# A change to a kernel

A Trainium2 kernel in Tile. Each change is traced through the code before it is run; then its result is given, and at the end why.

## The inputs

From the reference program:

~~~python
D_MODEL = 1024
BATCH = 1
SEQ = 1024
DEPTH = 1
GRID_W = 64
CTX_LEN = 256
MIX_WIDTH = D_MODEL
POOL_WIDTH = MIX_WIDTH // 2
N_POOL_GROUPS = 4
POOL_GROUP_DIM = POOL_WIDTH // N_POOL_GROUPS
POOL_WINDOWS = (2, 4, 8, 16)
ATTN_WIDTH = MIX_WIDTH - POOL_WIDTH
N_HEADS = 8
HEAD_DIM = ATTN_WIDTH // N_HEADS
NA_KH = 8
NA_KW = 16
NA_QB = 16
NA_KB = 32
NA_NCB = GRID_W // NA_QB
D_FF = 4 * D_MODEL
N_MOD = 6
EPS = 1e-6
kernel_name = 'hybrid_pool_natten_dit_block'
_drawn_inputs = setup_inputs
def setup_inputs(seed: int = 0) -> dict:
    key = jax.random.key(seed)
    ks = jax.random.split(key, 17)
    D = D_MODEL
    nrm = jax.random.normal
    return {
        'x': nrm(ks[0], (BATCH, SEQ, D), jnp.float32),
        'c': nrm(ks[1], (BATCH, D), jnp.float32),
        'ctx': nrm(ks[2], (BATCH, CTX_LEN, D), jnp.float32),
        'c_ctx': nrm(ks[3], (D,), jnp.float32),
        'w_mod': nrm(ks[4], (DEPTH, D, N_MOD * D), jnp.float32) * (0.5 * D ** -0.5),
        'b_mod': nrm(ks[5], (DEPTH, N_MOD * D), jnp.float32) * 0.02,
        'g_pre_mix': 1.0 + 0.1 * nrm(ks[6], (DEPTH, D), jnp.float32),
        'g_post_mix': 1.0 + 0.1 * nrm(ks[7], (DEPTH, D), jnp.float32),
        'g_pre_mlp': 1.0 + 0.1 * nrm(ks[8], (DEPTH, D), jnp.float32),
        'g_post_mlp': 1.0 + 0.1 * nrm(ks[9], (DEPTH, D), jnp.float32),
        'w_in': nrm(ks[10], (DEPTH, D, POOL_WIDTH + 3 * ATTN_WIDTH), jnp.float32) * D ** -0.5,
        'pool_w': nrm(ks[11], (DEPTH, N_POOL_GROUPS, POOL_GROUP_DIM, POOL_GROUP_DIM), jnp.float32) * POOL_GROUP_DIM ** -0.5,
        'pool_scale': 1.0 + 0.1 * nrm(ks[12], (DEPTH, POOL_WIDTH), jnp.float32),
        'rpb': 0.1 * nrm(ks[13], (DEPTH, N_HEADS, 2 * NA_KH - 1, 2 * NA_KW - 1), jnp.float32),
        'w_out': nrm(ks[14], (DEPTH, MIX_WIDTH, D), jnp.float32) * MIX_WIDTH ** -0.5,
        'w_mlp_in': nrm(ks[15], (DEPTH, D, D_FF), jnp.float32) * D ** -0.5,
        'w_mlp_out': nrm(ks[16], (DEPTH, D_FF, D), jnp.float32) * D_FF ** -0.5,
    }
def setup_inputs(seed=0):
    import zlib
    import numpy as np
    out = dict(_drawn_inputs(seed))
    spreads = {}
    factors = {'rpb': 8.0}
    for name, (base, spread) in spreads.items():
        noise = np.random.default_rng([zlib.crc32(name.encode()), seed]).standard_normal(out[name].shape)
        drawn = base * np.exp(spread * noise) if base else spread * noise
        out[name] = __import__('jax').numpy.asarray(drawn.astype(out[name].dtype))
    for name, factor in factors.items():
        out[name] = (out[name] * factor).astype(out[name].dtype)
    return out
~~~

## The kernel

This version passes the check below. Parts that the changes do not touch are left out, as marked.

~~~python
from contextlib import ExitStack, contextmanager
import numpy as np
import concourse.bass as bass
import concourse.tile as tile
from concourse import mybir
from concourse.masks import make_identity
from concourse._compat import with_exitstack
F32 = mybir.dt.float32
F32R = mybir.dt.float32r
AF = mybir.ActivationFunctionType
ALU = mybir.AluOpType
PSUM = bass.MemoryType.PSUM
DRAM = bass.MemoryType.DRAM
P = 128
D = 1024
KT = D // P
SEQ = 1024
NT = SEQ // P
CTX = 256
GW = 64
NH = 8
HD = 64
KH, KW = 8, 16
ROWS = SEQ // GW
DFF = 4096
EPS = 1e-6
WINDOWS = (2, 4, 8, 16)
BIG = 3.0e38
QR, QC = 16, 8
NM = GW // QC
NLOC = 3 * P
NKEY = NLOC + CTX
TR, TC = 31, 31
ULEN = QR * TC - 7
def _mask_table():
    m = np.zeros((P, 2, 3, QR, QC), np.float32)
    kr, kc = np.arange(QR)[:, None], np.arange(QC)[None, :]
    for q in range(P):
        r, c = QR - 1 - q // QC, QC - 1 - q % QC
        rs = min(max(r - KH // 2, 0), ROWS - KH)
        for i in range(3):
            rel = QC * (i - 1) + kc - c
            row = (kr >= rs) & (kr < rs + KH) & (kc >= 0)
            m[q, 0, i] = np.where(row, 0.0, BIG)
            m[q, 1, i] = np.where(row & (rel >= -(KW // 2)) & (rel < KW // 2), 0.0, BIG)
    return m.reshape(P, 2 * NLOC)
def _edge_table():
    e = np.zeros((len(WINDOWS), 16), np.float32)
    for g, w in enumerate(WINDOWS):
        lo, hi = w // 2, w - 1 - w // 2
        for i in range(lo):
            e[g, i] = 1.0 / (i + hi + 1)
        for i in range(hi):
            t = SEQ - hi + i
            e[g, 8 + i] = 1.0 / (SEQ - (t - lo))
    return e.reshape(1, -1)
def _pick_table():
    e = np.zeros((P, 4), np.float32)
    for w in range(2):
        for v in range(2):
            e[32 * w + v, 2 * w + v] = e[64 + 32 * w + v, 2 * w + v] = 1.0
    return e
@with_exitstack
def hybrid_block(ctx, tc, x, ctx_in, w_mod, b_mod, gp1, gp2, w_in, pool_w, rpb, w_out, w1, w2, vectors,
                 mask, edge, out):
    nc = tc.nc
    sub, mul, add = ALU.subtract, ALU.mult, ALU.add
    const = ctx.enter_context(tc.tile_pool(name="const", bufs=1))
    wraw = ctx.enter_context(tc.tile_pool(name="wraw", bufs=4))
    whl = ctx.enter_context(tc.tile_pool(name="whl", bufs=8))
    act = ctx.enter_context(tc.tile_pool(name="act", bufs=33))
    small = ctx.enter_context(tc.tile_pool(name="small", bufs=1))
    dram = ctx.enter_context(tc.tile_pool(name="dram", bufs=1, space=DRAM))
    def cst(name, shape, dt=F32):
        return const.tile(shape, dt, tag=name, name=name)
    def sm(name, n, bufs=1):
        return small.tile([P, n], F32, tag=name.split("_")[0], name=name, bufs=bufs)
    def page(name, dt=F32):
        return act.tile([P, 1024], dt, tag="pg", name=name)
    @contextmanager
    def in_order(*engines):
        block = nc.cur_bb
        n = len(block.bb.instructions)
        last = {}
        yield last
        assert nc.cur_bb is block
        for i in block.bb.instructions[n:]:
            if i.engine in engines:
                if i.engine in last:
                    tc.add_manual_dep(i, last[i.engine].name,
                                      mybir.DependencyInfo(mybir.DependencyClass.NoSync, mybir.DependencyReason.DATA),
                                      reason="order")
                last[i.engine] = i
    tiles = lambda a: a.rearrange("(r m c) d -> m r c d", r=QR, m=NM)
    xg, og = tiles(x), tiles(out)
# ... lines 96 to 100 left out
    nc.vector.memset(nhalf, -0.5)
    def mean_square(junk, src, ms):
        nc.scalar.activation(junk, src, AF.Square, scale=D ** -0.5, accum_out=ms)
    def rsqrt_of(name, ms, more=None):
        v = sm(f"v{name}", 1, 4)
        if more is None:
            nc.vector.tensor_scalar_add(v, ms, EPS)
        else:
            nc.vector.scalar_tensor_tensor(v, ms, EPS, more, add, add)
        r = sm(f"r{name}", 1, 4)
        nc.gpsimd.tensor_tensor(r, v, nhalf, ALU.pow)
        return r
    def split(src, hi, lo):
        nc.scalar.copy(hi, src)
        nc.vector.tensor_tensor(lo, src, hi.bitcast(F32), sub)
    def load(name, src):
        raw = wraw.tile([P, 1024], F32, tag="raw", name=f"{name}w")
        nc.sync.dma_start(raw.rearrange("p (a b) -> p a b", b=src.shape[-1]), src)
        return raw
    def high_low(name, raw):
        hi = whl.tile([P, 1024], F32R, tag="hl", name=f"{name}h")
        lo = whl.tile([P, 1024], F32R, tag="hl", name=f"{name}l")
        split(raw, hi, lo)
        return hi, lo
    def weights(name, src):
        return high_low(name, load(name, src))
    def pair(w, kk, c0, n):
        return w[2 * kk * P : (2 * kk + 2) * P, c0 : c0 + n].rearrange("(a p) f -> p a f", p=P)
    def wk(w, k, lo, c, n):
        return w[k // 2][lo][:, (k % 2) * 512 + c : (k % 2) * 512 + c + n]
    def three(ps, ahi, alo, bhi, blo, first, last, more=False):
        nc.tensor.matmul(ps, ahi, bhi, start=first, stop=False, skip_group_check=more)
        nc.tensor.matmul(ps, ahi, blo, start=False, stop=False, skip_group_check=more)
        nc.tensor.matmul(ps, alo, bhi, start=False, stop=last, skip_group_check=more)
    def modulated(tmp, name, src, scale, shift, hi, lo, n, on_act=False):
        h = tmp.tile([P, 512], F32, tag="t", name=f"{name}t")
        if on_act:
            nc.scalar.activation(h[:, :n], src, AF.Identity, bias=shift, scale=scale)
            nc.scalar.copy(hi, h[:, :n])
        else:
            nc.scalar.activation(hi, src, AF.Identity, bias=shift, scale=scale)
            nc.vector.tensor_scalar(h[:, :n], src, scale, shift, mul, add)
        nc.vector.tensor_tensor(lo, h[:, :n], hi.bitcast(F32), sub)
    def mod_sum(name, c, alloc, sT):
        acc = alloc(f"acc{name}")
        nc.gpsimd.memset(acc, 0.0)
        nc.gpsimd.dma_start(acc[0:1, :], b_mod[c * D : (c + 1) * D].rearrange("(o d) -> o d", o=1))
        yield acc
        for k in range(KT):
            w = load(f"wm{name}_{k}", w_mod[k * P : (k + 1) * P, c * D : (c + 1) * D])
            nc.vector.scalar_tensor_tensor(acc, w, sT[:, k : k + 1], acc, mul, add)
            yield acc
    def mod_gate(name, acc, gp, bank):
        g = load(f"gp{name}", gp.rearrange("(o d) -> o d", o=1).to_broadcast([P, D]).rearrange("p (a b) -> p a b", a=2))
        for h in range(2):
            hs = slice(h * 512, (h + 1) * 512)
            ps = bank(f"pg{name}{h}")
            nc.tensor.matmul(ps, ones, acc[:, hs], start=True, stop=True)
            nc.vector.tensor_tensor(acc[:, hs], ps, g[:, hs], mul)
    def mod_column(name, acc, bank):
        ps = bank(f"pc{name}")
        for k in range(KT):
            nc.tensor.matmul(ps[:, k : k + 1], acc[:, k * P : (k + 1) * P], ones[:, 0:1], start=True, stop=True)
        return ps[:, :KT]
    sx = cst("sx", [P, KT])
    a2, s2 = cst("a2", [P, KT]), cst("s2", [P, KT])
    with tc.tile_pool(name="ps1", bufs=8, space=PSUM) as ps1, tc.tile_pool(name="tmp1", bufs=3) as tmp:
        def bank(name):
            return ps1.tile([P, 512], F32, tag="mm", name=name)
        def once(name, shape):
            return tmp.tile(shape, F32, tag=name, name=name, bufs=1)
        ET = mybir.EngineType
        startup = ExitStack()
        last = startup.enter_context(in_order(ET.PE, ET.Activation, ET.DVE, ET.SP))
# ... lines 175 to 177 left out
        g1c, g2c, pscol, pck = cols[:, 32:40], cols[:, 40:48], cols[:, 48:52], cols[:, 52:56]
        def token_tile(name, src):
            t = page(name)
            nc.sync.dma_start(t, src)
            return t
        def mod_load(q, kh, w):
            src = w_mod[:, w * D + q * 256 : w * D + (q + 1) * 256].rearrange("(h k p) f -> h p k f", p=P, h=2)
            t = page(f"wm{q}_{kh}_{w}")
            nc.sync.dma_start(t.rearrange("p (k f) -> p k f", k=4), src[kh])
            return t
# ... lines 188 to 204 left out
        def normalise(name, pages):
            jk = page(f"jk{name}")
            rs = []
            for i, t in enumerate(pages + [None]):
                if t is not None:
                    ms = sm(f"ms{name}_{i}", 1, 4)
                    mean_square(jk, t, ms)
                    rs.append(rsqrt_of(f"t{name}_{i}", ms))
                if i:
                    nc.vector.tensor_scalar_mul(pages[i - 1], pages[i - 1], rs[i - 1])
        def turned(name, pages, k):
            pt = bank(name)
            for i, t in enumerate(pages):
                nc.tensor.transpose(pt[:, i * P : (i + 1) * P], t[:, k * P : (k + 1) * P], ident)
            return pt
# ... lines 220 to 231 left out
        s1 = [cst(f"s1{v}", [P, KT]) for v in range(2)]
        def mod_rows(q):
            pm = bank(f"pm{q}")[:, :256]
            for k in range(KT):
                for w in range(2):
                    c = 2 * (k % 2) + w
                    o = (k % 4) * 256
                    nc.tensor.matmul(pm[32 * c : 32 * c + 32, :], sT[:, k, :], wm[q][k // 4][w][:, o : o + 256],
                                     start=(k < 2), stop=(k >= KT - 2))
            mr = tmp.tile([P, 256], F32, tag="mrow", name=f"mrow{q}", bufs=2)
            nc.scalar.copy(mr, pm)
            return mr
        def shift_scale(q, mr):
            pt = bank(f"pmt{q}")
            for j in range(2):
                nc.tensor.matmul(pt[:, 4 * j : 4 * j + 4], mr[:, j * P : (j + 1) * P], pck, start=True, stop=True)
            pv = pt[:, :8].rearrange("p (j w v) -> p w v j", w=2, v=2)
            hs = slice(2 * q, 2 * q + 2)
            for v in range(2):
                nc.vector.tensor_tensor(a1[v][:, hs], pv[:, 1, v], b_sc[:, hs], add)
                nc.vector.tensor_tensor(a1[v][:, hs], a1[v][:, hs], g1c[:, hs], mul)
                nc.vector.tensor_tensor(s1[v][:, hs], pv[:, 0, v], b_sh[:, hs], add)
        hx = [[None] * KT for _ in range(2)]
        def latent(b, k, src):
            h = page(f"hx{b}_{k}", F32R)
            modulated(tmp, f"hx{b}_{k}", src, a1[0][:, k : k + 1], s1[0][:, k : k + 1], h[:, :512], h[:, 512:], 512,
                      on_act=(b == 1))
            hx[b][k] = h
        def feature_group(ps, w, c, b, ks):
            for k in ks:
                h = hx[b][k]
                three(ps, wk(w, k, 0, c, P), wk(w, k, 1, c, P), h[:, :512], h[:, 512:], k == 0, k == KT - 1)
# ... lines 264 to 266 left out
        def quarter(q):
            wgt.append(high_low(f"wk{q}", raw_k[q]))
            return mod_rows(q)
# ... lines 270 to 302 left out
        def background(n=1):
            for _ in range(n):
                while rest:
                    try:
                        next(rest[0])
                        break
                    except StopIteration:
                        rest.pop(0)
        def mod_features(name, c, use):
            for acc in mod_sum(name, c, page, sx):
                yield
            use(mod_column(name, acc, bank))
        rest.append(mod_features("sh", 3, lambda p: nc.vector.tensor_copy(s2, p)))
        rest.append(mod_features("sc", 4, lambda p: nc.vector.scalar_tensor_tensor(a2, p, 1.0, g2c, add, mul)))
        def in_group(name, c0):
            return [weights(f"{name}{kk}", pair(w_in, kk, c0, 512)) for kk in range(KT // 2)]
        def token_group(ps, w, hk):
            for k in range(KT):
                hi, lo = hk(k)
                three(ps, hi, lo, wk(w, k, 0, 0, 512), wk(w, k, 1, 0, 512), k == 0, k == KT - 1)
# ... lines 323 to 344 left out
        for i in range(2):
# ... lines 346 to 350 left out
            for j in range(4):
                nc.tensor.transpose(pt[:, j * P : (j + 1) * P], kct[:, i, j * P : (j + 1) * P], ident)
            nc.scalar.copy(kcp.rearrange("p (j i t) -> p i j t", j=4, i=2)[:, i],
                               pt.rearrange("p (j t) -> p j t", j=4))
        kc = kcp.rearrange("p (j t) -> p j t", j=4)
        vp = [page(f"v{i}") for i in range(4)]
        for m in range(NM):
            ps = bank(f"pv{m}")
            token_group(ps, wgt, lat_tok(m // 4, m % 4))
            nc.scalar.copy(vp[m // 2][:, (m % 2) * 512 : (m % 2) * 512 + 512], ps)
            background()
        vb = [vp[m // 2][:, (m % 2) * 512 : (m % 2) * 512 + 512] for m in range(NM)]
        wgt = in_group("wu", 0)
        pwt = once("pwt", [P, 4, P])
        nc.sync.dma_start(pwt, pool_w.rearrange("g c d -> c g d"))
        edg = once("edg", [P, 4, 16])
        nc.sync.dma_start(edg, edge.rearrange("o (g e) -> o g e", g=4).to_broadcast([P, 4, 16]))
        yT, dT = [], []
        def pooled(g):
            up, w = yT[g], WINDOWS[g]
            lo, hi = w // 2, w - 1 - w // 2
            bufs = [page(f"sa{g}"), page(f"sb{g}")]
            cur, span, i = up, 1, 0
            while span < w:
                nxt = bufs[i % 2]
                i += 1
                n = SEQ - 2 * span + 1
                nc.vector.tensor_tensor(nxt[:, :n], cur[:, :n], cur[:, span : span + n], add)
                cur, span = nxt, 2 * span
            ed = tmp.tile([P, 16], F32, tag="ed", name=f"ed{g}", bufs=2)
            nc.vector.reduce_sum(ed[:, 0:1], up[:, 0 : hi + 1], axis=mybir.AxisListType.X)
            for q in range(1, lo):
                nc.vector.tensor_tensor(ed[:, q : q + 1], ed[:, q - 1 : q], up[:, hi + q : hi + q + 1], add)
            if hi:
                nc.vector.reduce_sum(ed[:, 7 + hi : 8 + hi], up[:, SEQ - 1 - lo : SEQ], axis=mybir.AxisListType.X)
            for q in range(hi - 2, -1, -1):
                t = SEQ - hi + q
                nc.vector.tensor_tensor(ed[:, 8 + q : 9 + q], ed[:, 9 + q : 10 + q], up[:, t - lo : t - lo + 1], add)
            dp = bufs[i % 2]
            nc.vector.scalar_tensor_tensor(dp[:, lo : SEQ - hi], cur[:, : SEQ - w + 1], 1.0 / w,
                                           up[:, lo : SEQ - hi], mul, sub)
            nc.vector.tensor_tensor(ed[:, :lo], ed[:, :lo], edg[:, g, :lo], mul)
            nc.vector.tensor_tensor(dp[:, :lo], ed[:, :lo], up[:, :lo], sub)
            if hi:
                nc.vector.tensor_tensor(ed[:, 8 : 8 + hi], ed[:, 8 : 8 + hi], edg[:, g, 8 : 8 + hi], mul)
                nc.vector.tensor_tensor(dp[:, SEQ - hi :], ed[:, 8 : 8 + hi], up[:, SEQ - hi :], sub)
            return dp
        def pool_out(g, dp):
            dv = dp.rearrange("p (r m c) -> p m r c", r=QR, m=NM)
            for b in range(2):
                ps = bank(f"py{g}_{b}")
                nc.tensor.matmul(ps, pwt[:, g, :], dv[:, 4 * b : 4 * b + 4], start=True, stop=True)
                nc.scalar.activation(yT[g][:, b * 512 : (b + 1) * 512], ps, AF.Identity, scale=pscol[:, g : g + 1])
        for g in range(4):
            up = page(f"u{g}")
            for b in range(2):
                ps = bank(f"pu{g}_{b}")
                feature_group(ps, wgt, g * P, b, range(KT))
                nc.scalar.copy(up.rearrange("p (r m c) -> p m r c", r=QR, m=NM)[:, 4 * b : 4 * b + 4],
                                   ps.rearrange("p (m r c) -> p m r c", m=4, r=QR))
                background()
            yT.append(up)
            dT.append(pooled(g))
            if g:
                pool_out(g - 1, dT[g - 1])
        background(99)
        wgt = in_group("wq", 512)
        qT = [[None] * 2 for _ in range(4)]
        for b in range(2):
            for j in range(4):
                ps = bank(f"pq{j}_{b}")
                feature_group(ps, wgt, j * P, b, range(KT))
                if b == 0 and j == 0:
                    pool_out(3, dT[3])
                if j % 2 == 0:
                    qp = page(f"q{b}_{j}")
                qT[j][b] = qp[:, (j % 2) * 512 : (j % 2) * 512 + 512]
                nc.scalar.activation(qT[j][b].rearrange("p (m t) -> p m t", t=P)[:, :, ::-1],
                                     ps.rearrange("p (m t) -> p m t", t=P), AF.Identity, scale=-(HD ** -0.5))
    mix = [[None] * 8 for _ in range(2)]
    with (
        tc.tile_pool(name="ps_s", bufs=2, space=PSUM) as ps_s,
        tc.tile_pool(name="ps_t", bufs=2, space=PSUM) as ps_t,
        tc.tile_pool(name="ps_o", bufs=2, space=PSUM) as ps_o,
        tc.tile_pool(name="att", bufs=1) as att,
    ):
        mskp = page("msk")[:, : 2 * NLOC]
        nc.sync.dma_start(mskp, mask)
        msk = mskp.rearrange("p (a i r c) -> p a i r c", a=2, i=3, r=QR)
        tabs = [[page(f"tab{i}{e}") for e in range(2)] for i in range(2)]
# ... lines 441 to 443 left out
        def tables(j):
            u = page(f"U{j}").rearrange("p (e t) -> p e t", e=2)
            for e in range(2):
                base = rpb.offset + (2 * j + e) * TR * TC
                nc.sync.dma_start(u[:, e, :ULEN], bass.AP(tensor=rpb.tensor, offset=base,
                                                                 ap=[[TC, QR], [1, QC], [1, ULEN]]))
            for e in range(2):
                uv = u[:, e, : QR * TC].rearrange("p (r c) -> p r c", c=TC)
                t = tabs[j % 2][e]
                for a, o in ((1, 0), (0, NKEY)):
                    for i in range(3):
                        nc.gpsimd.tensor_tensor(
                            t[:, o + i * P : o + (i + 1) * P].rearrange("p (r c) -> p r c", c=QC),
                            msk[:, a, i], uv[:, :, i * QC : (i + 1) * QC], sub)
        units = [(j, m) for j in range(4) for m in range(NM)]
        probs, least, sums, turns, outs = {}, {}, {}, {}, {}
        def scores(i):
            j, m = units[i]
            inner = 0 < m < NM - 1
            n = NKEY if inner else 4 * P
            o = 1 if m == 0 else 0
            q = qT[j][m // 4]
            cols = slice((m % 4) * P, (m % 4 + 1) * P)
            heads = [slice(e * HD, (e + 1) * HD) for e in range(2)]
            S = [ps_s.tile([P, 1024], F32, tag="S", name=f"S{j}_{m}_{e}") for e in range(2)]
            if inner:
                parts = ((128, kT[j][:, (m - 1) * P : (m + 2) * P]), (512, kc[:, j, :]))
            else:
                parts = ((0, kc[:, j, :]), (256, kT[j][:, (m + o - 1) * P : (m + o + 1) * P]))
            for c0, keys in parts:
                for e, hs in enumerate(heads):
                    nc.tensor.matmul(S[e][:, c0 : c0 + keys.shape[1]], q[hs, cols], keys[hs], start=True, stop=True)
            halves = lambda a: a.rearrange("p (a b) -> p a b", a=2)
            for e in range(2):
                t = tabs[j % 2][e]
                sp = att.tile([P, NKEY], F32, tag="sp", name=f"sp{j}_{m}_{e}", bufs=6)[:, :n]
                if inner:
                    s, bt, to = S[e][:, 128:768], t[:, :NKEY], sp
                else:
                    s, to = halves(S[e][:, 0:512]), halves(sp)
                    if o:
                        bt = halves(t[:, 2 * P : 8 * P])[:, :, P:]
                    else:
                        bt = halves(t[:, NLOC : NLOC + 512])
                nm = sm(f"nm_{i}_{e}", 1, 6)
                nc.vector.tensor_tensor_reduce(out=to, in0=s, in1=bt, scale=1.0, scalar=BIG, op0=add, op1=ALU.min,
                                               accum_out=nm)
                probs[i, e] = sp
                least[i, e] = nm
        def exps(i, e):
            su = sm(f"su_{i}_{e}", 1, 6)
            sp = probs[i, e]
            nc.scalar.activation(sp, sp, AF.Exp, bias=least[i, e], scale=-1.0, accum_out=su)
            sums[i, e] = su
        def shares(i):
            for e in range(2):
                ri = sm(f"ri_{i}_{e}", 1, 6)
                nc.vector.reciprocal(ri, sums[i, e])
                nc.vector.tensor_scalar_mul(probs[i, e], probs[i, e], ri)
        def turn(i, e):
            j, m = units[i]
            if e < 2:
                if e == 0:
                    turns[i] = [page(f"pt{i}").rearrange("p (e i t) -> p e i t", e=2, i=4), None]
                t = ps_t.tile([P, 512], F32, tag="T", name=f"T{i}_{e}")
                for c in range(4):
                    nc.tensor.transpose(t[:, c * P : (c + 1) * P], probs[i, e][:, c * P : (c + 1) * P], ident)
                nc.scalar.copy(turns[i][0][:, e], t.rearrange("p (i t) -> p i t", i=4))
            elif 0 < m < NM - 1:
                t = ps_t.tile([P, 512], F32, tag="T", name=f"T{i}_x")
                for e in range(2):
                    nc.tensor.transpose(t[:, e * P : (e + 1) * P], probs[i, e][:, 4 * P : 5 * P], ident)
                px = page(f"px{i}")[:, : 2 * P].rearrange("p (e t) -> p e t", e=2)
                nc.vector.tensor_copy(px, t[:, : 2 * P].rearrange("p (e t) -> p e t", e=2))
                turns[i][1] = px
        def values(i):
            j, m = units[i]
            b = m // 4
            if m % 4 == 0:
                outs[j, b] = ps_o.tile([P, 512], F32, tag="po", name=f"po{j}_{b}")
            po = outs[j, b]
            vc = [vcp[:, 0:512], vcp[:, 512:1024]]
            if 0 < m < NM - 1:
                vs = vb[m - 1 : m + 2] + vc
            else:
                o = 1 if m == 0 else 0
                vs = vc + vb[m + o - 1 : m + o + 1]
            pt, px = turns[i]
            for c, v in enumerate(vs):
                for e in range(2):
                    f = (2 * j + e) * HD
                    nc.tensor.matmul(po[e * HD : (e + 1) * HD, (m % 4) * P : (m % 4 + 1) * P], v[:, f : f + HD],
                                     pt[:, e, c] if c < 4 else px[:, e], start=(c == 0), stop=(c == len(vs) - 1))
            if m % 4 == 3:
                mp = page(f"mix{b}_{4 + j}", F32R)
                hi, lo = (mp[:, o : o + 512].rearrange("p (m t) -> p m t", t=P) for o in (0, 512))
                pv = po.rearrange("p (m t) -> p m t", t=P)[:, :, ::-1]
                nc.scalar.copy(hi, pv)
                nc.vector.tensor_tensor(lo, pv, hi.bitcast(F32), sub)
                mix[b][4 + j] = mp
        N = len(units)
        tables(0)
        gate1 = mod_sum("ga", 2, page, sx)
        with in_order(ET.PE, ET.Activation, ET.DVE):
            for i in range(N + 3):
                if i < N and units[i][1] == 2 and units[i][0] < 3:
                    tables(units[i][0] + 1)
                if i % 3 == 0:
                    G1 = next(gate1, None) or G1
                if i < N:
                    scores(i)
                for e in range(2):
                    if 1 < i <= N + 1:
                        turn(i - 2, e)
                    if i < N:
                        exps(i, e)
                if 0 < i <= N:
                    shares(i - 1)
                if i > 2:
                    values(i - 3)
                if 1 < i <= N + 1:
                    turn(i - 2, 2)
    with tc.tile_pool(name="ps2", bufs=8, space=PSUM) as ps2, tc.tile_pool(name="tmp2", bufs=4) as tmp:
        def bank(name):
            return ps2.tile([P, 512], F32, tag="mm", name=name)
        for g in range(4):
            for b in range(2):
                mp = page(f"mix{b}_{g}", F32R)
                split(yT[g][:, b * 512 : (b + 1) * 512], mp[:, :512], mp[:, 512:])
                mix[b][g] = mp
        mod_gate("a", G1, gp1, bank)
        order = (4, 5, 6, 0, 1, 2, 3, 7)
        ssm = [sm(f"ssm{h}", NT) for h in range(2)]
        mp1 = [page(f"mp1_{t}") for t in range(NT)]
        def out_group(h):
            wo = {kk: weights(f"wo{h}_{kk}", pair(w_out, kk, h * 512, 512)) for kk in (2, 3, 0, 1)}
            hs = slice(h * 512, (h + 1) * 512)
            for t in range(NT):
                b, i = t // 4, t % 4
                ps = bank(f"pw{h}_{t}")
                for n, k in enumerate(order):
                    mp = mix[b][k]
                    three(ps, mp[:, i * P : (i + 1) * P], mp[:, 512 + i * P : 512 + (i + 1) * P],
                          wk(wo, k, 0, 0, 512), wk(wo, k, 1, 0, 512), n == 0, n == 7)
                jk = tmp.tile([P, 512], F32, tag="t", name=f"jo{h}_{t}")
                mean_square(jk, ps, ssm[h][:, t : t + 1])
                nc.vector.tensor_tensor(mp1[t][:, hs], ps, G1[:, hs], mul)
                yield t
        for _ in out_group(0):
            pass
        x1d = [dram.tile([P, D], F32, tag=f"x1_{t}", name=f"x1_{t}") for t in range(NT)]
        tok = {}
        plain = {}
        def normal_pair(b, kp):
            f = page(f"nf{b}_{kp}")
            for o in range(2):
                k = 2 * kp + o
                pt = bank(f"px{b}_{k}")
                for i in range(4):
                    nc.tensor.transpose(pt[:, i * P : (i + 1) * P], mp1[4 * b + i][:, k * P : (k + 1) * P], ident)
                fo = f[:, o * 512 : (o + 1) * 512]
                if b and o:
                    nc.vector.tensor_scalar(fo, pt, a2[:, k : k + 1], s2[:, k : k + 1], mul, add)
                else:
                    nc.scalar.activation(fo, pt, AF.Identity, bias=s2[:, k : k + 1], scale=a2[:, k : k + 1])
            return f
        def token_part(name, kp, f):
            hi, lo = page(f"th{name}_{kp}", F32R), page(f"tl{name}_{kp}", F32R)
            split(f, hi, lo)
            tok[name, kp] = hi, lo
        def first_half():
            for kp in (0, 1, 2, 3):
                plain[0, kp] = normal_pair(0, kp)
                token_part("B11" if kp < 2 else "B21", kp % 2, plain[0, kp])
        def second_half():
            for kp in range(2):
                b11, b21 = plain[0, kp], plain[0, kp + 2]
                b12, b22 = normal_pair(1, kp), normal_pair(1, kp + 2)
                t1, t2 = page(f"t1_{kp}"), page(f"t2_{kp}")
                nc.vector.tensor_tensor(t1, b12, b11, sub)
                nc.vector.tensor_tensor(t2, b22, t1, sub)
                token_part("T2", kp, t2)
                token_part("T1", kp, t1)
                nc.vector.tensor_tensor(b12, b22, b12, sub)
                token_part("T3", kp, b12)
                token_part("B22", kp, b22)
                nc.vector.tensor_tensor(b21, b21, t2, sub)
                token_part("T4", kp, b21)
        for t in out_group(1):
            rs = rsqrt_of(f"m_{t}", ssm[0][:, t : t + 1], ssm[1][:, t : t + 1])
            xt = page(f"xr{t}")
            nc.sync.dma_start(xt, xg[t])
            nc.vector.scalar_tensor_tensor(xt, mp1[t], rs, xt, mul, add)
            nc.gpsimd.dma_start(x1d[t], xt)
            ms = sm(f"sx_{t}", 1, 2)
            mean_square(mp1[t], xt, ms)
            nc.vector.tensor_scalar_mul(mp1[t], xt, rsqrt_of(f"n_{t}", ms))
            if t == 4:
                first_half()
        NF = DFF // P
        NPAIR = NF // 2
        EARLY = 5
        hidd = [[dram.tile([P, 512], F32, tag=f"hd{b}_{f}", name=f"hd{b}_{f}") for f in range(NF)] for b in range(2)]
        def weight_parts(p, which):
            raw = []
            for kh in range(2):
                r = load(f"wa{p}_{kh}_{which[0]}", w1[kh * 512 : (kh + 1) * 512, p * 256 : (p + 1) * 256]
                         .rearrange("(a p) f -> p a f", p=P))
                raw.append(r.rearrange("p (a f) -> p a f", a=4))
            a = {(i, kh): raw[kh][:, :, i * P : (i + 1) * P] for i in range(2) for kh in range(2)}
            blocks = lambda v: v.rearrange("p (a f) -> p a f", a=4)
            made = {}
            def combined(n, x, y, op):
                made[n] = blocks(tmp.tile([P, 512], F32, tag="t", name=f"{n}_{p}"))
                nc.vector.tensor_tensor(made[n], x, y, op)
            for n in which:
                if n == "S2":
                    combined("S1", a[1, 0], a[1, 1], add)
                    combined("S2", made["S1"], a[0, 0], sub)
                elif n == "S3":
                    combined("S3", a[0, 0], a[1, 0], sub)
                elif n == "S4":
                    combined("S4", a[0, 1], made["S2"], sub)
                src = {"A11": a[0, 0], "A12": a[0, 1], "A22": a[1, 1]}.get(n)
                if src is None:
                    src = made[n]
                w = whl.tile([P, 1024], F32R, tag="hl", name=f"wp{n}_{p}")
                split(src, blocks(w[:, :512]), blocks(w[:, 512:]))
                yield w
        def product(ps, w, name, begin):
            for k in range(4):
                hi, lo = (t[:, (k % 2) * 512 : (k % 2) * 512 + 512] for t in tok[name, k // 2])
                three(ps, w[:, k * P : (k + 1) * P], w[:, 512 + k * P : 512 + (k + 1) * P], hi, lo,
                      begin and k == 0, k == 3, more=not begin)
        def part(name):
            return tmp.tile([P, 512], F32, tag="z", name=name, bufs=7)
        def squared(p, i, b, src):
            r = part(f"r{p}_{i}_{b}")
            nc.scalar.activation(r, src, AF.Relu)
            nc.scalar.activation(r, r, AF.Square)
            nc.scalar.dma_start(hidd[b][2 * p + i], r)
        early = {}
        def pair_first(p):
            x = bank(f"phx{p}")
            product(x, next(parts), "B11", True)
            s1 = part(f"s1_{p}")
            nc.scalar.copy(s1, x)
            return x, s1
        def pair_second(p, x):
            product(x, next(parts), "B21", False)
            squared(p, 0, 0, x)
        def lookahead(gens, n):
            ahead = []
            for g in gens:
                for w in g:
                    ahead.append(w)
                    if len(ahead) > n:
                        yield ahead.pop(0)
            yield from ahead
        def sequence():
            for p in range(0, EARLY, 2):
                both = [weight_parts(q, ("A11", "A12")) for q in (p, p + 1) if q < EARLY]
                for _ in range(2):
                    for g in both:
                        yield next(g)
            for p in range(NPAIR):
                yield from weight_parts(p, ("S2", "S1", "S3", "S4", "A22") if p < EARLY else
                                        ("A11", "S2", "S1", "S3", "A12", "S4", "A22"))
        parts = lookahead([sequence()], 4)
        gate2 = mod_sum("gb", 5, page, sx)
        with in_order(ET.PE):
            for p in range(0, EARLY, 2):
                both = [q for q in (p, p + 1) if q < EARLY]
                for q in both:
                    early[q] = pair_first(q)
                for q in both:
                    pair_second(q, early[q][0])
                if p == 0:
                    second_half()
            for p in range(NPAIR):
                x, s1 = early.get(p) or pair_first(p)
                y = bank(f"phy{p}")
                product(y, next(parts), "T2", True)
                u2 = part(f"u2_{p}")
                nc.vector.tensor_tensor(u2, y, s1, add)
                z = bank(f"phz{p}")
                product(z, next(parts), "T1", True)
                s5 = part(f"s5_{p}")
                nc.scalar.copy(s5, z)
                v = bank(f"phv{p}")
                product(v, next(parts), "T3", True)
                c22 = part(f"c22_{p}")
                nc.vector.tensor_tensor(c22, v, u2, add)
                nc.vector.tensor_tensor(c22, c22, s5, add)
                squared(p, 1, 1, c22)
                if p >= EARLY:
                    pair_second(p, x)
                product(z, next(parts), "B22", False)
                c12 = part(f"c12_{p}")
                nc.vector.tensor_tensor(c12, z, u2, add)
                squared(p, 0, 1, c12)
                product(v, next(parts), "T4", False)
                c21 = part(f"c21_{p}")
                nc.vector.tensor_tensor(c21, v, u2, add)
                squared(p, 1, 0, c21)
                if p:
                    G2 = next(gate2, None) or G2
                else:
                    G2 = next(gate2)
        mod_gate("b", G2, gp2, bank)
        FC = 4
        NC = NF // FC
        def split_pages(name, raw):
            hi, lo = page(f"{name}h", F32R), page(f"{name}l", F32R)
            split(raw, hi, lo)
            return hi, lo
        for b in range(2):
            ps = [[bank(f"py{b}_{t}_{h}") for h in range(2)] for t in range(4)]
            for c in range(NC):
                hid = []
                for ff in range(2):
                    r = wraw.tile([P, 1024], F32, tag="raw", name=f"hr{b}_{c}_{ff}")
                    for o in range(2):
                        nc.sync.dma_start(r[:, o * 512 : (o + 1) * 512], hidd[b][c * FC + 2 * ff + o])
                    hid.append(split_pages(f"hid{b}_{c}_{ff}", r))
                wv = [[split_pages(f"wb{b}_{c}_{h}_{ff}", load(f"wb{b}_{c}_{h}_{ff}", pair(w2, c * 2 + ff, h * 512, 512)))
                       for ff in range(2)] for h in range(2)]
                for t in range(4):
                    for h in range(2):
                        for f in range(FC):
                            hh, hl = (v[:, (f % 2) * 512 + t * P : (f % 2) * 512 + (t + 1) * P] for v in hid[f // 2])
                            three(ps[t][h], hh, hl, wk(wv[h], f, 0, 0, 512), wk(wv[h], f, 1, 0, 512),
                                  c == 0 and f == 0, c == NC - 1 and f == FC - 1)
                    if c < NC - 1:
                        continue
                    m = 4 * b + t
                    xt = page(f"xo{m}")
                    nc.sync.dma_start(xt, x1d[m])
                    z = page(f"z{m}")
                    sq = []
                    for h in range(2):
                        y = ps[t][h]
                        sq.append(sm(f"sy{h}_{m}", 1, 2))
                        jk = tmp.tile([P, 512], F32, tag="t", name=f"jy{h}_{m}")
                        mean_square(jk, y, sq[h])
                        nc.vector.tensor_tensor(z[:, h * 512 : (h + 1) * 512], y, G2[:, h * 512 : (h + 1) * 512], mul)
                    rs = rsqrt_of(f"y_{m}", sq[0], sq[1])
                    for h in range(2):
                        hs = slice(h * 512, (h + 1) * 512)
                        nc.vector.scalar_tensor_tensor(xt[:, hs], z[:, hs], rs, xt[:, hs], mul, add)
                        nc.sync.dma_start(og[m][:, :, hs], xt[:, hs])
_OUT = ((1, SEQ, D), "float32")
def kernel(x, c, ctx, c_ctx, w_mod, b_mod, g_pre_mix, g_post_mix, g_pre_mlp, g_post_mlp,
           w_in, pool_w, pool_scale, rpb, w_out, w_mlp_in, w_mlp_out):
    import concourse.bacc as bacc
    from concourse.bass_utils import run_bass_kernel_spmd
    arr = lambda a: np.ascontiguousarray(np.asarray(a))
    rp = np.zeros((NH, TR, TC), np.float32)
    rp[:, KH : KH + 2 * KH - 1, :] = np.asarray(rpb)[0]
    cols = [np.asarray(v).reshape(-1, P).T for v in
            (c, c_ctx, np.asarray(b_mod)[0, : 2 * D], g_pre_mix, g_pre_mlp, pool_scale)]
    ins = {
        "x": arr(x)[0], "ctx": arr(ctx)[0], "w_mod": arr(w_mod)[0], "b_mod": arr(b_mod)[0],
        "gp1": arr(g_post_mix)[0], "gp2": arr(g_post_mlp)[0], "w_in": arr(w_in)[0], "pool_w": arr(pool_w)[0],
        "rpb": rp, "w_out": arr(w_out)[0], "w1": arr(w_mlp_in)[0], "w2": arr(w_mlp_out)[0],
        "vectors": arr(np.concatenate(cols + [_pick_table()], axis=1)), "mask": _mask_table(), "edge": _edge_table(),
    }
    nc = bacc.Bacc("TRN2", target_bir_lowering=False, num_devices=1)
    args = [nc.dram_tensor(f"in_{n}", a.shape, mybir.dt.from_np(a.dtype), kind="ExternalInput").ap()
            for n, a in ins.items()]
    args.append(nc.dram_tensor("out_0", (SEQ, D), F32, kind="ExternalOutput").ap())
    with tile.TileContext(nc) as tc:
        hybrid_block(tc, *args)
    r = run_bass_kernel_spmd(nc, [{f"in_{n}": a for n, a in ins.items()}], core_ids=[0])
    return r.results[0]["out_0"].reshape(1, SEQ, D)
~~~

## The check

Each version is built for the chip and then run in the instruction-level simulator with its race detector on. The run must end, and the outputs must be finite and agree with the reference within bounds. A version can fail by a data race, a semaphore race, a deadlock, NaN or inf, wrong values, a read of memory that it has not written, or a refusal by the build. The simulator fills memory that was never written with NaN and refuses most reads of bytes that still belong to an earlier tile. Tile gives a tile its slot at its first write; tiles of one tag take their slots in the order in which the code first writes them, while other ready work may be reordered; a deadlock over slots is found when the kernel is built.

## Change 1, to the kernel above

~~~diff
--- before.py
+++ after.py
@@ -563,9 +563,10 @@
                     values(i - 3)
                 if 1 < i <= N + 1:
                     turn(i - 2, 2)
-    with tc.tile_pool(name="ps2", bufs=8, space=PSUM) as ps2, tc.tile_pool(name="tmp2", bufs=4) as tmp:
-        def bank(name):
-            return ps2.tile([P, 512], F32, tag="mm", name=name)
+    with tc.tile_pool(name="ps2", bufs=8, space=PSUM) as ps2:
+      def bank(name):
+          return ps2.tile([P, 512], F32, tag="mm", name=name)
+      with tc.tile_pool(name="tmp2", bufs=4) as tmp:
         for g in range(4):
             for b in range(2):
                 mp = page(f"mix{b}_{g}", F32R)
@@ -643,7 +644,8 @@
         NF = DFF // P
         NPAIR = NF // 2
         EARLY = 5
-        hidd = [[dram.tile([P, 512], F32, tag=f"hd{b}_{f}", name=f"hd{b}_{f}") for f in range(NF)] for b in range(2)]
+        hidd = {n: [dram.tile([P, 1024], F32, tag=f"hd{n}_{g}", name=f"hd{n}_{g}") for g in range(NPAIR // 2)]
+                for n in ("A11", "A12", "A22", "S1", "S2", "S3", "S4")}
         def weight_parts(p, which):
             raw = []
             for kh in range(2):
@@ -677,11 +679,12 @@
                       begin and k == 0, k == 3, more=not begin)
         def part(name):
             return tmp.tile([P, 512], F32, tag="z", name=name, bufs=7)
-        def squared(p, i, b, src):
-            r = part(f"r{p}_{i}_{b}")
+        def squared(src, r):
             nc.scalar.activation(r, src, AF.Relu)
             nc.scalar.activation(r, r, AF.Square)
-            nc.scalar.dma_start(hidd[b][2 * p + i], r)
+            return r
+        def keep(name, p, src):
+            nc.scalar.dma_start(hidd[name][p // 2][:, (p % 2) * 512 : (p % 2) * 512 + 512], src)
         early = {}
         def pair_first(p):
             x = bank(f"phx{p}")
@@ -691,7 +694,9 @@
             return x, s1
         def pair_second(p, x):
             product(x, next(parts), "B21", False)
-            squared(p, 0, 0, x)
+            r = squared(x, part(f"c11_{p}"))
+            keep("A11", p, r)
+            return r
         def lookahead(gens, n):
             ahead = []
             for g in gens:
@@ -710,7 +715,6 @@
                 yield from weight_parts(p, ("S2", "S1", "S3", "S4", "A22") if p < EARLY else
                                         ("A11", "S2", "S1", "S3", "A12", "S4", "A22"))
         parts = lookahead([sequence()], 4)
-        gate2 = mod_sum("gb", 5, page, sx)
         with in_order(ET.PE):
             for p in range(0, EARLY, 2):
                 both = [q for q in (p, p + 1) if q < EARLY]
@@ -735,63 +739,140 @@
                 c22 = part(f"c22_{p}")
                 nc.vector.tensor_tensor(c22, v, u2, add)
                 nc.vector.tensor_tensor(c22, c22, s5, add)
-                squared(p, 1, 1, c22)
+                r22 = squared(c22, c22)
+                keep("A22", p, r22)
+                sa, sb = page(f"sa{p}"), page(f"sb{p}")
                 if p >= EARLY:
-                    pair_second(p, x)
+                    r11 = pair_second(p, x)
+                else:
+                    r11 = sb[:, 512:]
+                    nc.sync.dma_start(r11, hidd["A11"][p // 2][:, (p % 2) * 512 : (p % 2) * 512 + 512])
                 product(z, next(parts), "B22", False)
                 c12 = part(f"c12_{p}")
                 nc.vector.tensor_tensor(c12, z, u2, add)
-                squared(p, 0, 1, c12)
+                r21 = squared(c12, c12)
+                nc.vector.tensor_tensor(sa[:, :512], r21, r22, add)
+                keep("S1", p, sa[:, :512])
+                nc.vector.tensor_tensor(sa[:, 512:], sa[:, :512], r11, sub)
+                keep("S2", p, sa[:, 512:])
+                nc.vector.tensor_tensor(sb[:, :512], r11, r21, sub)
+                keep("S3", p, sb[:, :512])
                 product(v, next(parts), "T4", False)
                 c21 = part(f"c21_{p}")
                 nc.vector.tensor_tensor(c21, v, u2, add)
-                squared(p, 1, 0, c21)
-                if p:
-                    G2 = next(gate2, None) or G2
-                else:
-                    G2 = next(gate2)
-        mod_gate("b", G2, gp2, bank)
-        FC = 4
-        NC = NF // FC
-        def split_pages(name, raw):
-            hi, lo = page(f"{name}h", F32R), page(f"{name}l", F32R)
-            split(raw, hi, lo)
+                r12 = squared(c21, c21)
+                keep("A12", p, r12)
+                nc.vector.tensor_tensor(sb[:, 512:], r12, sa[:, 512:], sub)
+                keep("S4", p, sb[:, 512:])
+      with tc.tile_pool(name="tmp3", bufs=4) as tmp:
+        NG = NPAIR // 2
+        w2v = w2.rearrange("(k i p) n -> i p k n", i=2, p=P)
+        def columns(raw, i, h, g):
+            nc.sync.dma_start(raw.rearrange("p (a f) -> p a f", a=2), w2v[i][:, 2 * g : 2 * g + 2, h * 512 : (h + 1) * 512])
+            return raw
+        def wcols(name, i, h, g):
+            return columns(wraw.tile([P, 1024], F32, tag="raw", name=f"{name}_{g}"), i, h, g)
+        def hidden(name, g):
+            r = tmp.tile([P, 1024], F32, tag="h", name=f"hr{name}_{g}", bufs=4)
+            nc.sync.dma_start(r, hidd[name][g])
+            hi, lo = page(f"hh{name}_{g}", F32R), page(f"hl{name}_{g}", F32R)
+            split(r, hi, lo)
             return hi, lo
-        for b in range(2):
-            ps = [[bank(f"py{b}_{t}_{h}") for h in range(2)] for t in range(4)]
-            for c in range(NC):
-                hid = []
-                for ff in range(2):
-                    r = wraw.tile([P, 1024], F32, tag="raw", name=f"hr{b}_{c}_{ff}")
-                    for o in range(2):
-                        nc.sync.dma_start(r[:, o * 512 : (o + 1) * 512], hidd[b][c * FC + 2 * ff + o])
-                    hid.append(split_pages(f"hid{b}_{c}_{ff}", r))
-                wv = [[split_pages(f"wb{b}_{c}_{h}_{ff}", load(f"wb{b}_{c}_{h}_{ff}", pair(w2, c * 2 + ff, h * 512, 512)))
-                       for ff in range(2)] for h in range(2)]
-                for t in range(4):
-                    for h in range(2):
-                        for f in range(FC):
-                            hh, hl = (v[:, (f % 2) * 512 + t * P : (f % 2) * 512 + (t + 1) * P] for v in hid[f // 2])
-                            three(ps[t][h], hh, hl, wk(wv[h], f, 0, 0, 512), wk(wv[h], f, 1, 0, 512),
-                                  c == 0 and f == 0, c == NC - 1 and f == FC - 1)
-                    if c < NC - 1:
-                        continue
-                    m = 4 * b + t
-                    xt = page(f"xo{m}")
-                    nc.sync.dma_start(xt, x1d[m])
-                    z = page(f"z{m}")
-                    sq = []
-                    for h in range(2):
-                        y = ps[t][h]
-                        sq.append(sm(f"sy{h}_{m}", 1, 2))
-                        jk = tmp.tile([P, 512], F32, tag="t", name=f"jy{h}_{m}")
-                        mean_square(jk, y, sq[h])
-                        nc.vector.tensor_tensor(z[:, h * 512 : (h + 1) * 512], y, G2[:, h * 512 : (h + 1) * 512], mul)
-                    rs = rsqrt_of(f"y_{m}", sq[0], sq[1])
-                    for h in range(2):
-                        hs = slice(h * 512, (h + 1) * 512)
-                        nc.vector.scalar_tensor_tensor(xt[:, hs], z[:, hs], rs, xt[:, hs], mul, add)
-                        nc.sync.dma_start(og[m][:, :, hs], xt[:, hs])
+        def four(name):
+            return [bank(f"{name}_{t}") for t in range(4)]
+        def halves(name):
+            both = [page(f"{name}{i}") for i in range(2)]
+            return [both[t // 2][:, (t % 2) * 512 : (t % 2) * 512 + 512] for t in range(4)]
+        def token_sums(ps, t, groups, first, last, more):
+            n = 2 * len(groups)
+            for j in range(n):
+                a, w = groups[j // 2]
+                o = (j % 2) * 512
+                three(ps[t], a[0][:, o + t * P : o + (t + 1) * P], a[1][:, o + t * P : o + (t + 1) * P],
+                      w[0][:, o : o + 512], w[1][:, o : o + 512], first and j == 0, last and j == n - 1, more=more)
+        def block_product(ps, groups, first, last, more=False):
+            for t in range(4):
+                token_sums(ps, t, groups, first, last, more)
+        t1, t2 = [], []
+        ends = lambda g: (g == 0, g == NG - 1)
+        gate2 = mod_sum("gb", 5, page, sx)
+        with in_order(ET.PE):
+            x = four("pyx")
+            for g in range(NG):
+                t1.append(columns(page(f"b11_{g}"), 0, 0, g))
+                a, w = hidden("A11", g), high_low(f"b11_{g}", t1[g])
+                block_product(x, [(a, w)], *ends(g))
+                G2 = next(gate2)
+            for G2 in gate2:
+                pass
+            s1 = halves("s1")
+            for t in range(4):
+                nc.scalar.copy(s1[t], x[t])
+            y = four("pyy")
+            for g in range(NG):
+                b12, b22 = wcols("b12", 0, 1, g), wcols("b22", 1, 1, g)
+                nc.vector.tensor_tensor(t1[g], b12, t1[g], sub)
+                t2.append(page(f"t2_{g}"))
+                nc.vector.tensor_tensor(t2[g], b22, t1[g], sub)
+                a, w = hidden("S2", g), high_low(f"t2_{g}", t2[g])
+                block_product(y, [(a, w)], *ends(g))
+                a, w = hidden("A12", g), high_low(f"b21_{g}", wcols("b21", 1, 0, g))
+                block_product(x, [(a, w)], False, g == NG - 1, more=True)
+            u2 = halves("u2")
+            for t in range(4):
+                nc.vector.tensor_tensor(u2[t], y[t], s1[t], add)
+            mod_gate("b", G2, gp2, bank)
+            sq = [sm(f"sy{h}", NT) for h in range(2)]
+            def gated(m, h, src, dst):
+                jk = tmp.tile([P, 512], F32, tag="t", name=f"jy{h}_{m}", bufs=3)
+                mean_square(jk, src, sq[h][:, m : m + 1])
+                nc.vector.tensor_tensor(dst, src, G2[:, h * 512 : (h + 1) * 512], mul)
+            c11 = halves("c11")
+            for t in range(4):
+                gated(t, 0, x[t], c11[t])
+            v, z = four("pyv"), four("pyz")
+            for g in range(NG):
+                b12, b22 = wcols("b12", 0, 1, g), wcols("b22", 1, 1, g)
+                nc.vector.tensor_tensor(b12, b22, b12, sub)
+                a, w = hidden("S3", g), high_low(f"t3_{g}", b12)
+                block_product(v, [(a, w)], *ends(g))
+                a, w = hidden("S1", g), high_low(f"t1_{g}", t1[g])
+                block_product(z, [(a, w)], *ends(g))
+            c22, s5 = halves("c22"), halves("s5")
+            for t in range(4):
+                nc.vector.tensor_tensor(c22[t], v[t], u2[t], add)
+                nc.scalar.copy(s5[t], z[t])
+            for t in range(4):
+                nc.vector.tensor_tensor(c22[t], c22[t], s5[t], add)
+                gated(4 + t, 1, c22[t], c22[t])
+            def finish(m, h, src, other):
+                xt = page(f"xo{m}")
+                nc.sync.dma_start(xt, x1d[m])
+                c = tmp.tile([P, 512], F32, tag="t", name=f"c{m}", bufs=3)
+                nc.vector.tensor_tensor(c, src, u2[m % 4], add)
+                gated(m, h, c, c)
+                rs = rsqrt_of(f"y_{m}", sq[0][:, m : m + 1], sq[1][:, m : m + 1])
+                for hh, y in ((1 - h, other), (h, c)):
+                    hs = slice(hh * 512, (hh + 1) * 512)
+                    nc.vector.scalar_tensor_tensor(xt[:, hs], y, rs, xt[:, hs], mul, add)
+                    nc.sync.dma_start(og[m][:, :, hs], xt[:, hs])
+            FINAL = 2
+            gv, gz = [], []
+            for g in range(NG):
+                b22, b21 = wcols("b22", 1, 1, g), wcols("b21", 1, 0, g)
+                nc.vector.tensor_tensor(b21, b21, t2[g], sub)
+                gv.append((hidden("A22", g), high_low(f"t4_{g}", b21)))
+                if g < NG - FINAL:
+                    block_product(v, gv[g:], False, False, more=True)
+                gz.append((hidden("S4", g), high_low(f"b22_{g}", b22)))
+                if g < NG - FINAL:
+                    block_product(z, gz[g:], False, False, more=True)
+            for t in range(4):
+                token_sums(v, t, gv[-FINAL:], False, True, True)
+                finish(4 + t, 0, v[t], c22[t])
+            for t in range(4):
+                token_sums(z, t, gz[-FINAL:], False, True, True)
+                finish(t, 1, z[t], c11[t])
 _OUT = ((1, SEQ, D), "float32")
 def kernel(x, c, ctx, c_ctx, w_mod, b_mod, g_pre_mix, g_post_mix, g_pre_mlp, g_post_mlp,
            w_in, pool_w, pool_scale, rpb, w_out, w_mlp_in, w_mlp_out):
~~~

### Trace

1. Hunks in the diff's order.
 - ps2 (8 banks, tag "mm") becomes the outer pool, and tmp2 is nested in it.
 - hidd becomes a dict of 7 names × 8 DRAM tiles [P,1024].
 - squared takes its destination; keep writes half p % 2 of tile p // 2.
 - pair_second returns r11 (tag "z", 7 slots).
 - gate2 leaves the first product loop.
 - Each p gains pages sa and sb (tag "pg", 33 slots), an early reload of r11, and the stores S1 to S4.
 - The second product is rewritten in tmp3 ("h" 4 slots, "t" 3 slots), using wraw 4, whl 8, banks x, y, v, z, and sq [P,8].

2. Space. tmp2 holds "t" 4 × 2 KiB and "z" 7 × 2 KiB, 22 KiB. tmp3 holds "h" 4 × 4 KiB and "t" 3 × 2 KiB, also 22 KiB, opened after tmp2 closes. The sy0 and sy1 tags go from two [P,1] slots to one [P,8], 8 against 32 payload bytes each. Pages, wraw and whl keep their counts, so the peak grows by at most some tens of bytes.

3. Does the block algebra hold? In the first product c12 is (i=0, tokens half 1) and c21 is (i=1, tokens half 0). For the second product the left matrix is tokens × features: A11=r11, A12=squared(c21)=r12, A21=squared(c12)=r21, A22=r22. The code stores S1=r21+r22, S2=S1−r11, S3=r11−r21, S4=r12−S2. On the weight side T1=b12−b11, T2=b22−T1, T3=b22−b12, T4=b21−T2. The accumulators are x=A11·B11+A12·B21, u2=P1+S2·T2, v=S3·T3+A22·T4, z=S1·T1+S4·B22. Then C21=v+u2, C12=z+u2, and C22=u2+S3·T3+S1·T1 (c22 is taken before v receives T4). This is the Winograd form with T4 negated and its product added. `finish(4 + t, 0, v[t], c22[t])` takes half 1, column half 0; `finish(t, 1, z[t], c11[t])` the other. The targets match.

4. Indices. hidd[name][g] holds pairs 2g and 2g+1, whose feature blocks are 2p+i. `w2.rearrange("(k i p) n -> i p k n", i=2, p=P)` gives block 2k+i with k in 2g..2g+1. token_sums uses o=(j%2)*512 on both operands, so j=0 is pair 2g and j=1 pair 2g+1. At g=7 this is k=14,15 of 16. In bounds.

5. Who writes the half behind the early `nc.sync.dma_start(r11, hidd["A11"][p // 2]...)`? For p=0..4 pair_second(p) ran in the early loop and kept A11 half p%2. p=4 reads half 0 of tile 2; half 1 comes later at p=5 and is not read yet. The Trainium skill (DMA: Bandwidth & Descriptors) says only the completion semaphore orders such a store and load, and both are accesses of one Tile DRAM tile, so the dependence is generated. sb[:, 512:] is overwritten by S4 after S2 and S3 have read r11, all on DVE on one tracked tile. Closed.

6. Tag "z" at p=0: live s1_0..4 (5), u2_0 makes 6 and s1_0 goes, s5 6, c22 7. s5 is freed by the second c22 add. c12: s1_1..4, u2, c22, c12 = 7. c21: c22 is freed by S1 and its store; c12 by S3, which needs r11 from the reload; neither needs c21. At p=5: u2, c22, c11, c12, then c21, at most 5. No cycle.

7. Pages in the first product: tok has seven names × 2 × 2 = 28. sa and sb make 30, leaving 3. sa_p waits at most for sa and sb of earlier pairs, whose readers are DVE and stores. The former gate2 accumulator is gone. In the second product the tok pages are free. y loop end: t1 8, t2 8, s1 2, G2 1, u2 2 = 21, leaving 12 for hidden pairs. v/z loop: 8+8+2+2+1 = 21. Final loop: t2 8, u2, c11, c22, s5 8, G2 1, held hidden pages 8, at most 25 in all. Fits.

8. whl: the last loop delays g=6 and g=7. t4_6, b22_6, t4_7, b22_7, each hi and lo, hold 8 of 8. Does anything else need whl before token_sums? g=0..5 are consumed by block_product before g=6 in PE order, and nothing after g=7 allocates whl. Exactly full, with no waiter.

9. wraw: y uses b12, b22, b21 per g; all are consumed by DVE or split within that trip, in first-write order. The last loop uses two per g. No tile outlives its trip.

10. Banks: x 4 and y 4 fill 8. mod_gate needs 2 and gets y's after the u2 adds, which need only finished y and s1. x is freed by gated into c11, which needs G2, whose banks came from y. v and z then take all 8. No circle.

11. Accumulation flags. x starts at g=0, j=0 in each bank, and s1 is copied before the unstarted y-loop matmuls add. PSUM — Partial Sum Buffer in the Trainium skill says a matmul without first_mm adds where bits are set, and ACT or DVE reads leave bits alone. Each t has its own bank, so no other start clears it. The same holds for v and z, read for c22 and s5 before the last products; start is False there and `more=True` skips the group check.

12. gate2 yields 9 times: 8 `next` calls for g=0..7, then the for loop takes the ninth. G2 is the complete sum before mod_gate. The generator parts is exhausted under tmp2 (10 early, 5×5, 11×7), so no weight tile is taken from tmp3.

13. sq columns: sq[0][0..3] from c11, sq[1][4..7] from c22, sq[0][4+t] and sq[1][t] in finish, all before rsqrt_of reads them. Tag "t": c and jy use two of 3 slots. G2, c and xt are in SBUF, and GpSimd touches only SBUF scalars. In-place operands coincide exactly.

14. Names sa0, t2_0, s10 and b12_0 repeat earlier names while their tags stay proper; the printed lines show no rule that this breaks, which leaves a small residue of doubt.

15. Weighing: the riskiest access is the early reload of r11 from DRAM, closed by `keep("A11", p, r)` in pair_second on the same tile. Next is the full whl tag, closed by `if g < NG - FINAL`. Rounding grows through the sums, but the operands keep hi and lo parts. No fault was followed to a failure, so a pass is forecast.

Verdict before the run: it passes the check (chance of passing: 83 in 100).

### Result

The version passed the check. It also gave the right result on a Trainium2 chip.

## Why change 1 passed

A near version deadlocked:

~~~text
DeadlockException: Deadlock detected!
Tile c12_0_4708 (needed by I-4709, InstTensorTensor from kernel.py::752) is waiting for a slot of tag 'z' of pool 'tmp2' (bufs=7); all of that tag's slots are held by r0_1_1_4685, ra_0_4689, s1_1_4351, s1_2_4515, s1_3_4533, s1_4_4599, u2_0_4638.
Tile wpS1_3_4915 (needed by I-4916, InstTensorCopy from kernel.py::114) is waiting for a slot of tag 'hl' of pool 'whl' (bufs=8); all of that tag's slots are held by wpA22_1_4747, wpA22_2_4871, wpS1_2_4791, wpS2_2_4773, wpS2_3_4897, wpS3_2_4817, wpS4_1_4723, wpS4_2_4847.
[cut]
~~~

From that version to this one:

~~~diff
--- before.py
+++ after.py
@@ -680,6 +680,5 @@
         def part(name):
             return tmp.tile([P, 512], F32, tag="z", name=name, bufs=7)
-        def squared(p, i, b, src):
-            r = part(f"r{p}_{i}_{b}")
+        def squared(src, r):
             nc.scalar.activation(r, src, AF.Relu)
             nc.scalar.activation(r, r, AF.Square)
@@ -696,5 +695,5 @@
         def pair_second(p, x):
             product(x, next(parts), "B21", False)
-            r = squared(p, 0, 0, x)
+            r = squared(x, part(f"c11_{p}"))
             keep("A11", p, r)
             return r
@@ -741,16 +740,16 @@
                 nc.vector.tensor_tensor(c22, v, u2, add)
                 nc.vector.tensor_tensor(c22, c22, s5, add)
-                r22 = squared(p, 1, 1, c22)
+                r22 = squared(c22, c22)
                 keep("A22", p, r22)
+                sa, sb = page(f"sa{p}"), page(f"sb{p}")
                 if p >= EARLY:
                     r11 = pair_second(p, x)
                 else:
-                    r11 = part(f"ra_{p}")
+                    r11 = sb[:, 512:]
                     nc.sync.dma_start(r11, hidd["A11"][p // 2][:, (p % 2) * 512 : (p % 2) * 512 + 512])
                 product(z, next(parts), "B22", False)
                 c12 = part(f"c12_{p}")
                 nc.vector.tensor_tensor(c12, z, u2, add)
-                r21 = squared(p, 0, 1, c12)
-                sa, sb = page(f"sa{p}"), page(f"sb{p}")
+                r21 = squared(c12, c12)
                 nc.vector.tensor_tensor(sa[:, :512], r21, r22, add)
                 keep("S1", p, sa[:, :512])
@@ -762,5 +761,5 @@
                 c21 = part(f"c21_{p}")
                 nc.vector.tensor_tensor(c21, v, u2, add)
-                r12 = squared(p, 1, 0, c21)
+                r12 = squared(c21, c21)
                 keep("A12", p, r12)
                 nc.vector.tensor_tensor(sb[:, 512:], r12, sa[:, 512:], sub)
~~~

The narrowest place is tag `z` with `bufs=7`. At p=0, when `c12_0` is first written, the passing version holds `s1_1` to `s1_4`, `u2_0` and `c22_0`. That is six, so `c12_0` takes the seventh slot. `c21_0` then gets `c22_0`'s slot once the `sa[:, :512]` add and the A22 store have read it.

In the near version, the message lists `r0_1_1`, `ra_0`, `s1_1` to `s1_4` and `u2_0` as holding all seven while `c12_0` waits. `r0_1_1` is r22, whose add needs r21, which is made from `c12_0`. `ra_0` is read only after that sum. The later s1 tiles wait for later pairs. Nothing can free a slot.

Two edits remove this: `r22 = squared(c22, c22)` with `squared(src, r)`, and `r11 = sb[:, 512:]`. By count (not run) each is needed. With `ra_0` kept, the holders are again seven. With separate r tiles kept, `c12_0` takes the seventh and its result finds none. The `hl` wait in the message is likely downstream, as stalled products keep their weights.

The rule, a tile waits until a slot of its tag is released, comes from the message. The near version was refused while building, so no program reached a chip.

The trace in hindsight. The forecast was right, and step 6 decided it: its 7 of 7 at `c12` recounts correctly, and it shows that the slots of `c22` and `c12` are freed without `c21`. Its ranking was less good: step 15 names the r11 reload and `whl` as riskiest, while the near run failed on tag `z`.

Step 13 is false in "GpSimd touches only SBUF scalars": `mod_sum` runs `nc.gpsimd.memset(acc, 0.0)` on a [P,1024] page and a `nc.gpsimd.dma_start` into it. Both are legal in SBUF, so nothing follows.

Recounts agree for 28 tok pages, 21 and at most 25 pages later, `whl` 8 of 8, 9 yields and 112 weight tiles. The result settles step 14's doubt about repeated names, and the full `whl` tag of step 8. No deciding line was left out.

To carry over. When results of a software-pipelined loop are kept longer for new sums, count every live tile of the tag at each first write, including those held for later iterations, and check that some holder can be freed without the waiting tile.
